# A change to a kernel

A Trainium2 kernel in raw Bass. Each change is traced through the code before it is run; then its result is given, and at the end why.

## The inputs

From the reference program:

~~~python
D_MODEL = 1024
BATCH = 1
SEQ = 256
DEPTH = 2
GRID_W = 64
CTX_LEN = 256
Q_BLOCK = 128
ROPE_THETA = 10000.0
NORM_EPS = 1e-6
GQA_HEADS = 6
GQA_KV_HEADS = 2
GQA_GROUP = GQA_HEADS // GQA_KV_HEADS
HEAD_DIM = 64
MLA_HEADS = 6
MLA_NOPE = 64
MLA_ROPE = 32
MLA_QK = MLA_NOPE + MLA_ROPE
MLA_V = 64
MLA_Q_RANK = 256
MLA_KV_RANK = 128
POOL_WINDOWS = (2, 4, 8, 16)
POOL_GROUPS = len(POOL_WINDOWS)
POOL_GROUP_DIM = 64
POOL_WIDTH = POOL_GROUPS * POOL_GROUP_DIM
MIX_WIDTH = GQA_HEADS * HEAD_DIM + MLA_HEADS * MLA_V + POOL_WIDTH
IN_SIZES = (GQA_HEADS * HEAD_DIM, GQA_KV_HEADS * HEAD_DIM, GQA_KV_HEADS * HEAD_DIM,
            MLA_Q_RANK, MLA_KV_RANK, MLA_ROPE, POOL_WIDTH)
IN_WIDTH = sum(IN_SIZES)
D_FF = 4 * D_MODEL
N_MOD = 6
A_HEADS = 8
A_HEAD_DIM = 64
A_V_DIM = 2 * A_HEAD_DIM
A_WIDTH = A_HEADS * A_V_DIM
B_HEADS = 8
B_QK_DIM = 64
B_V_DIM = 128
B_WIDTH = B_HEADS * B_V_DIM
CONV_WIDTH = 4
CHUNK = 64
EPS = 1e-6
NEG_INIT = -1e30
D_IN = sum(SPLITS)
def setup_inputs(seed=0):
    out = dict(first_inputs(seed))
    for name, value in second_inputs(seed + 1).items():
        if name != "x":
            out[name + "_2"] = value
    return out
def setup_inputs(seed=0):
    import zlib
    import numpy as np
    out = dict(_drawn_inputs(seed))
    spreads = {}
    factors = {'g_q_gqa': 8.0,
     'g_k_gqa': 8.0,
     'g_cq': 8.0,
     'g_ckv': 6.669,
     'g_q_mla': 8.0,
     'g_k_mla': 8.0,
     'ls_pool': 2.789,
     'norm_g_2': 4.148,
     'q_norm_g_2': 8.0,
     'k_norm_g_2': 8.0,
     'lambda_qk_2': 2.895,
     'attn_norm_g_2': 8.0,
     'conv_b_2': 7.731,
     'igate_b_2': 64.0,
     'mlstm_norm_g_2': 8.0}
    for name, (base, spread) in spreads.items():
        noise = np.random.default_rng([zlib.crc32(name.encode()), seed]).standard_normal(out[name].shape)
        drawn = base * np.exp(spread * noise) if base else spread * noise
        out[name] = __import__('jax').numpy.asarray(drawn.astype(out[name].dtype))
    for name, factor in factors.items():
        out[name] = (out[name] * factor).astype(out[name].dtype)
    return out
~~~

## The kernel

This version passes the check below. Parts that the changes do not touch are left out, as marked.

~~~python
import math
from contextlib import ExitStack
import numpy as np
import concourse.bass as bass
from concourse import mybir
F32 = mybir.dt.float32
F32R = mybir.dt.float32r
BF16 = mybir.dt.bfloat16
I32 = mybir.dt.int32
ALU = mybir.AluOpType
ACT = mybir.ActivationFunctionType
AX_X = mybir.AxisListType.X
P = 128
D = 1024
KC = D // P
SEQ = 256
CTX = 256
TOK = CTX + SEQ
LAT = CTX
DEPTH = 2
# ... lines 21 to 24 left out
MH, MNOPE, MROPE, MV = 6, 64, 32, 64
# ... lines 26 to 41 left out
MS_LAG = 1
# ... lines 43 to 52 left out
RA = {"b_mod": 0, "g1": 48, "g2": 56, "ls": 64, "gq": 66, "gk": 67, "gcq": 68, "gckv": 70, "gqm": 71, "gkm": 72,
      "cctx": 73, "clat": 81}
NRA = 89
RB = {"g": 0, "gq": 8, "gk": 9, "ga": 10, "gm": 11, "cb": 12, "cw": 20, "ib": 52, "fb": 53, "lam": 54}
# ... lines 57 to 107 left out
def two_pi_parts():
    left, parts = 2 * math.pi, []
    for bits in (2.0 ** -5, 2.0 ** -13, 2.0 ** -21):
        part = math.floor(left / bits) * bits
        parts.append(part)
        left -= part
    return parts + [left]
def units_a(i):
    if i:
# ... lines 117 to 123 stand in the diff
    u += [(f"vm{t}", "copy", [2 + t % 2]) for t in range(4)]
    return u
def units_b():
    return [(f"aq{c}", "norm", [c % 4]) for c in range(8)] + [(f"ak{c}", "norm", [c % 4]) for c in range(8)]
ROPED = ("q0", "q1", "q2", "k")
# ... lines 129 to 146 left out
        for name, kind, banks in units:
# ... lines 148 to 254 left out
def tanh_order():
    order, late = [], None
    for name, c in MID:
        if name in ("az", "bz"):
            order.append((name, c))
        if late is not None:
            order.append(("bqk", late))
# ... lines 262 to 264 left out
def granules_of(i):
    g = []
    for name, _, n in mlp_slots(i):
        for m in range(4):
# ... lines 269 to 274 stand in the diff
    b = ("b", l)
    before = []
    for name, n in BEFORE:
        if name == "bif":
            before += [((name, l, 0), 0, None), ((name, l, 0), 1, (b, name))]
            continue
# ... lines 281 to 287 left out
    after = [((name, l, n), m, (b, name, 4 * n + m)) for name in AFTER for n in range(2) for m in range(4)]
# ... lines 289 to 300 left out
        for j, key in enumerate(mlp_slots(i)):
# ... lines 302 to 318 left out
def program(nc, A, out):
# ... lines 320 to 323 left out
    with ExitStack() as ctx:
# ... lines 325 to 331 left out
        def rounded_view(name, shape):
            return nc.alloc_sbuf_tensor_at(name + "_r", shape, F32R, offset=place[name])
# ... lines 334 to 340 left out
        hT = sb("hT", [P, KC, TOK])
        ring = sb("ring", [P, RING, KC, SLOT])
        big = sb("big", [P, 16384])
# ... lines 344 to 353 left out
        mod = sb("mod", [P, DEPTH, 48, 2])
# ... lines 355 to 357 left out
        nt = sb("nt", [P, 2, 512])
        rs = sb("rs", [P, 2, SEQ])
        pb = sb("pb", [P, 3, 512])
        pT = sb("pT", [P, 2, 4, SEQ])
# ... lines 362 to 371 left out
        IDENT = cc("ident")
# ... lines 373 to 378 left out
        big_r = rounded_view("big", [P, 16384])
        h_hi, h_lo = hT_r, big_r[:, 2 * KC * TOK:3 * KC * TOK].rearrange("p (k t) -> p k t", k=KC)
# ... lines 381 to 433 left out
        norms = rounded_view("nt", [P, KC, P])[:, :, :], rounded_view("rstd", [P, KC, P])[:, :, :]
        buffers = {("mlp", "third"): pair(over(3)), ("b", "h"): (hT_r[:, :, SEQ:SEQ + P], hT_r[:, :, SEQ + P:TOK]), ("b", "end"): pair(over(7)),
                   ("b", "spare"): spare, ("b", "norms"): norms, ("b", "mqk"): pair(over(4))}
# ... lines 437 to 442 stand in the diff
        th = w_ukv[:, 0, 0:2 * SEQ].rearrange("p (a t) -> p a t", a=2)
        gates = w_uq[0:8, :, :, :].rearrange("p a b c -> p (a b c)")[:, 0:9 * SEQ].rearrange("p (a t) -> p a t", a=9)
        y_tok = ring[:, 0, 0:4, :].rearrange("p a b -> p (a b)").rearrange("p (t d) -> p t d", t=2)
        posf = pb[:, 2, 0:SEQ]
        mod_acc = pT[:, :, :, :].rearrange("p a b c -> p a (b c)").rearrange("p a (s c) -> p a s c", s=2)
        posi = pT[:, 0, 0, :].bitcast(I32)
# ... lines 449 to 460 left out
        lo_ready = sem("lo_ready")
# ... lines 462 to 468 left out
        modA_made = sem("modA_made")
        modB_made = sem("modB_made")
# ... lines 471 to 475 left out
        h_ready = sem("h_ready")
# ... lines 477 to 513 left out
        def bank(key):
            return ps[:, use[key][0], :]
        def await_bank(eng, key):
            b, n = use[key]
            eng.wait_ge(filled[b], n + 1)
# ... lines 519 to 522 left out
        def drain(ins, key):
            ins.then_inc(drained[use[key][0]], 1)
        def await_drained(eng, key):
            b, n = use[key]
            eng.wait_ge(drained[b], n + 1)
# ... lines 528 to 563 left out
        granules, gran_bufs, gran_before, gran_cap = [], [], [], []
        first_gran = {}
        user = {}
        def phase(name, gs, bufs):
            first_gran[name] = len(granules)
            for j, g in enumerate(gs):
                buf = bufs(j)
                gran_before.append(user.get(buf))
                user[buf] = len(granules)
# ... lines 573 to 578 stand in the diff
        for l in range(DEPTH):
            before, mid, after = granules_b(l)
            n_before, n_after = len(before), len(before) + len(mid)
# ... lines 582 to 586 left out
        gran_no = {(key, m): n for n, (key, m, _) in enumerate(granules)}
        gran_of = {product: n for n, (_, _, product) in enumerate(granules) if product}
        gran_release, n_used = [], 0
        for _, _, product in granules:
            if product:
                b, n = use[product]
                gran_release.append((filled[b], n + 1))
            else:
                n_used += 1
                gran_release.append((gran_used, n_used))
        def split_views(g):
            key, m, _ = granules[g]
# ... lines 599 to 604 stand in the diff
            return (raw,) + tuple(x.rearrange("p (k a) c -> p k a c", a=4) for x in gran_bufs[g])
        def split_by(key):
# ... lines 607 to 612 stand in the diff
        slot_release = []
        for key in slots:
# ... lines 615 to 621 stand in the diff
        def sum_slot(k, T):
            return sq[:, 0 if k == 0 else 1 + (k - 1) % 2, 0:T]
        summed_at = {}
# ... lines 625 to 627 left out
        for fam in ("a", "b"):
            for i in range(DEPTH):
# ... lines 630 to 638 left out
                for key, chunks, applied in order:
# ... lines 640 to 647 left out
                    if key == (("a", 1), "n1"):
                        nt_total += KC
                        b, n = use[tag, "p1", 0]
                        rstd_release.append((drained[b], n + 1))
                    elif applied is not None:
                        rstd_release.append((drained[use[applied][0]], use[applied][1] + 1))
# ... lines 654 to 699 left out
        def _(sp):
            sp.dma_start(IDENT, A["consts"][:, 0:P]).then_inc(ident_landed, 16)
# ... lines 702 to 705 left out
            def source(key):
# ... lines 707 to 724 left out
            for n, key in enumerate(slots):
# ... lines 726 to 732 left out
                if n >= RING:
                    sp.wait_ge(*slot_release[n - RING])
# ... lines 735 to 740 left out
        def _(pool):
# ... lines 742 to 776 left out
            for i in range(DEPTH):
                tag = ("a", i)
                sets = range(2) if i == 0 else range(1, 2)
                s0, s1 = sets[0], 2
# ... lines 781 to 788 left out
                await_drained(pool, (tag, "p0", 0))
                await_drained(pool, (tag, "p1", 0))
# ... lines 791 to 856 left out
        def _(pe):
# ... lines 858 to 860 left out
            def start_bank(key):
                b, n = use[key]
                assert seen[b] == n, (key, b, n, seen[b])
                seen[b] += 1
                if n:
                    pe.wait_ge(drained[b], n)
                return ps[:, b, :]
            def fill(ins, key):
                ins.then_inc(filled[use[key][0]], 1)
# ... lines 870 to 874 left out
            tr = nc.tensor.transpose
# ... lines 876 to 896 left out
            def mean_squares(tag, name):
                parts, t0, T, dsts, _, ones, _, _ = unit_of(tag, name)
                squares((tag, name, "ms"), ones, parts, T, len(dsts))
            def rotate(tag, name):
                parts, t0, T, dsts, _, _, _, (rot, _, _) = unit_of(tag, name)
                key = (tag, name, "rot")
                b = start_bank(key)
                lat = dsts[0] if tag[0] == "b" else dsts[0][:, LAT - t0:]
# ... lines 905 to 911 stand in the diff
                    elif j - n < len(tail):
# ... lines 913 to 923 stand in the diff
                pe.wait_ge(rows_landed[s], 16 * sum(1 for row in param_rows() if row[0] == s))
                b = start_bank(("prm", s))
                n = NRA if s < DEPTH else NRB
                fill(tr(b[:, 0:n], prow[0:n, s, :], cc("ident", n, n)), ("prm", s))
# ... lines 928 to 938 left out
            def mod_products(n, ks):
# ... lines 940 to 942 left out
                for k in ks:
                    strip = slice(32 * (k % 4), 32 * (k % 4) + 32)
# ... lines 945 to 961 left out
            source = [None]
            def await_chunk(k):
                if source[0]:
                    sem_, before, step = source[0]
# ... lines 966 to 968 left out
            def split_product(n, hi, lo, T, order=tuple(range(KC))):
                key = granules[n][2]
                b = start_bank(key)
                pe.wait_ge(lo_ready, n + 1)
                w_hi, w_lo = gran_bufs[n]
                for j, k in enumerate(order):
                    await_chunk(j)
                    mm(b[:, 0:T], w_hi[:, k, :], hi(k), start=(j == 0), stop=False)
                    mm(b[:, 0:T], w_hi[:, k, :], lo(k), start=False, stop=False)
                    last = mm(b[:, 0:T], w_lo[:, k, :], hi(k), start=False, stop=(j == KC - 1))
                fill(last, key)
            def split_products_in_step(n0, hi, lo, T, third=False):
                keys = [granules[n0 + g][2] for g in range(2 + third)]
                banks = [start_bank(key) for key in keys]
                def chunk(g, k):
                    w_hi, w_lo = gran_bufs[n0 + g]
                    b = banks[g][:, 0:T]
                    mm(b, w_hi[:, k, :], hi(k), start=(k == 0), stop=False)
                    mm(b, w_hi[:, k, :], lo(k), start=False, stop=False)
                    last = mm(b, w_lo[:, k, :], hi(k), start=False, stop=(k == KC - 1))
                    if k == KC - 1:
                        fill(last, keys[g])
                pe.wait_ge(lo_ready, n0 + 2)
                for k in range(KC):
                    await_chunk(k)
                    chunk(0, k)
                    chunk(1, k)
                    if third and k == 1:
                        pe.wait_ge(lo_ready, n0 + 3)
                    if third and k % 2 and k < KC - 1:
                        chunk(2, k // 2)
                for k in range(KC // 2 - 1, KC if third else 0):
                    chunk(2, k)
# ... lines 1002 to 1007 left out
            h_seen = [0]
            pooled_seen = [0]
            ru = [0]
            for i in range(DEPTH):
# ... lines 1012 to 1017 left out
                else:
                    summed_squares((tag, "n1"), TOK)
                    w = slot(("win", i, 2))
                    for c in range(2):
                        cols = slice(MROPE + P * c, MROPE + P * (c + 1))
# ... lines 1023 to 1031 left out
                    fill(last, (tag, "shifted"))
                if i == 0:
                    mod_column(MOD_ORDER[0])
                    mod_column(MOD_ORDER[1])
# ... lines 1036 to 1043 stand in the diff
                    def w_slot(n):
                        if n not in held:
                            held[n] = slot(("win", i, n))
# ... lines 1047 to 1052 stand in the diff
                        plain_product((tag, name, 0), w_slot(0), 3 * P, P, full, TOK)
                    elif name == "cq":
                        for c in range(2):
                            plain_product((tag, name, c), w_slot(1), P * (1 + c), P, lat, TOK - t0)
                    elif name == "ckv":
                        plain_product((tag, name, 0), w_slot(1), 3 * P, P, full, TOK)
                    elif name == "v":
# ... lines 1060 to 1066 left out
                    elif name == "kr":
                        b, w = start_bank((tag, name, 0)), w_slot(2)
                        for k in range(KC):
                            strip = slice(32 * (k % 4), 32 * (k % 4) + 32)
# ... lines 1071 to 1075 left out
                    if name[:2] == "qm":
# ... lines 1077 to 1080 left out
                        await_drained(pe, (tag, "cq", 1))
# ... lines 1082 to 1085 left out
                    elif name[:2] == "km":
                        h = int(name[2:])
                        b = start_bank((tag, name, 0))
                        await_drained(pe, (tag, "ckv", 0))
                        await_drained(pe, (tag, "kr", 0))
# ... lines 1091 to 1093 left out
                    elif name[:2] == "vm":
# ... lines 1095 to 1097 left out
                        fill(mm(b[:, 0:MH * MV].rearrange("p (h c) -> p h c", h=MH), ckvT[:, t * P:(t + 1) * P], wv,
                                start=True, stop=True), (tag, name, 0))
                run_units(tag, units_a(i) + units_m(i), main)
                sets, groups = sets_of(i), groups_of(i)
# ... lines 1102 to 1108 stand in the diff
                    if j < steps:
                        pair, s = groups[j // 2]
                        if pair[0] == GQ and s == 0 and j % 2 == 0:
# ... lines 1112 to 1114 left out
                        q0, tiles = sets[s][0] + j % 2 * P, sets[s][1]
                        banks = [start_bank((tag, "s", 2 * j + e)) for e in range(2)]
# ... lines 1117 to 1197 left out
            for l in range(DEPTH):
                tag = ("b", l)
                def tokens_granule(name, n, m, x_hi, x_lo):
                    keys = [(tag, name, 2 * n + t) for t in range(2)]
                    banks = [start_bank(key) if m == 0 else bank(key) for key in keys]
                    g = gran_no[(name, l, n), m]
                    pe.wait_ge(lo_ready, g + 1)
# ... lines 1205 to 1248 left out
                def gates_granule(g):
# ... lines 1250 to 1252 left out
                    pe.wait_ge(lo_ready, n + 1)
# ... lines 1254 to 1268 left out
                for step in range(STEPS):
                    first, others = mid_of(step)
# ... lines 1271 to 1279 left out
                    if 0 <= p < 2 * NH2 and not odd:
# ... lines 1281 to 1287 left out
                        vt = av_tok if p < NH2 else mv_tok
# ... lines 1289 to 1350 left out
        def _(act):
# ... lines 1352 to 1365 left out
            def square_summed(key, k, last, t0):
                T = TOK - t0
# ... lines 1368 to 1371 left out
            def reciprocal_root(key, parts, T, width):
# ... lines 1373 to 1379 left out
                act_fn(nt[0:parts, n % 2, 0:T], r, ACT.Square).then_inc(rstd_ready, 1)
# ... lines 1381 to 1393 left out
            def hi_to(n):
                for g in range(n_hi[0], n):
                    n_slot = slot_no[granules[g][0]]
                    act.wait_ge(slot_landed[n_slot % RING], landed_at[n_slot])
                    if gran_before[g] is not None:
                        act.wait_ge(*gran_release[gran_before[g]])
# ... lines 1400 to 1419 stand in the diff
                        act_fn(hT[:, k, s * SEQ:(s + 1) * SEQ], nt[:, k % 2, s * SEQ:(s + 1) * SEQ], ACT.Identity,
                               bias=mod[:, i, which + k, s:s + 1]).then_inc(h_ready, 1)
            def gained(l, k):
                act_fn(g_hi[l][:, k, :], xT[:, k, LAT:TOK], ACT.Copy, scale=gain(DEPTH + l, RB["g"] + k))\
                    .then_inc(g_hi_ready, 1)
            def late_reduced(j, s):
# ... lines 1426 to 1430 left out
                drain(last, key)
            def unshifted(k):
                if k == 0:
                    act.wait_ge(modA_made, 2)
                act_fn(ahead[:, k, :], xT[:, k, LAT:TOK], ACT.Copy, scale=amod[:, 1, 0, k, 1:2]).then_inc(ahead_made, 1)
            def mod_row_copied(n):
                key = (("a", 0), "modrow", n)
# ... lines 1438 to 1455 stand in the diff
                        elif name == "kr":
                            await_bank(act, (tag, name, 0))
                            drain(act_fn(krT[:, :], bank((tag, name, 0))[:, :], ACT.Copy), (tag, name, 0))
                        elif name in ("p0", "p1"):
                            i = tag[1]
                            s0 = 0 if i == 0 else 1
                            await_bank(act, (tag, name, 0))
                            act.wait_ge(padded, i + 1)
                            drain(act_fn(upad[:, int(name[1]), s0:2, PAD:PAD + SEQ],
                                         bank((tag, name, 0))[:, 0:(2 - s0) * SEQ].rearrange("p (s t) -> p s t", t=SEQ),
                                         ACT.Copy), (tag, name, 0))
                        elif name[:2] == "vm":
# ... lines 1468 to 1475 stand in the diff
                tag = ("a", i)
                t0 = t0_of(i)
                s0 = t0 // SEQ
# ... lines 1479 to 1487 left out
                if i == 0:
                    act.wait_ge(tables_reduced, 2)
# ... lines 1490 to 1497 stand in the diff
                if i == 0:
                    for n in MOD_UNITS.values():
# ... lines 1500 to 1503 left out
                o0 = first_gran["wout", i]
                def mix_rounded(k, made):
                    await_drained(act, (tag,) + made)
                    act_fn(mix_hi[k][:, t0:TOK], mixT[:, k, t0:TOK], ACT.Copy).then_inc(mix_hi_ready, 1)
# ... lines 1508 to 1510 left out
                for j in range(steps + 2):
                    if j >= 2:
# ... lines 1513 to 1516 left out
                        for e in range(2):
                            key = (tag, "t", 2 * j - 4 + e)
                            await_bank(act, key)
                            drain(act_fn(weights_T(g, e)[:, 0:tiles, qt * P:(qt + 1) * P],
                                         bank(key)[:, 0:tiles * P].rearrange("p (j q) -> p j q", j=tiles), ACT.Copy), key)
                    if j < steps:
                        keys = sets[groups[j // 2][1]][1] * P
                        for u in (2 * j, 2 * j + 1):
# ... lines 1525 to 1528 left out
                            drain(act_fn(weights(u)[:, 0:keys], bank((tag, "s", u))[:, 0:keys], ACT.Exp, bias=st[:, 2:3],
# ... lines 1530 to 1557 left out
                for g in range(g0, g1):
# ... lines 1559 to 1570 left out
                    if key[1] == "up":
# ... lines 1572 to 1577 left out
                        drain(act_fn(f, bank(key)[:, 0:TOK - t0], ACT.Relu), key)
                        await_drained(act, key)
                        link(act_fn(f, f, ACT.Square))
                        act_fn(hid_hi[:, k, t0:TOK], f, ACT.Copy).then_inc(hid_ready, 1)
# ... lines 1582 to 1585 left out
            for l in range(DEPTH):
# ... lines 1587 to 1593 left out
                drain(act_fn(small[:, 0:2], bank((tag, "lam"))[:, 0:2], ACT.Exp), (tag, "lam"))
                for k in range(KC):
# ... lines 1596 to 1599 left out
                    act_fn(hb1_hi[:, k, :], nt[:, k % 2, 0:SEQ], ACT.Copy).then_inc(h_hi_ready, 1)
# ... lines 1601 to 1603 left out
                drain(act_fn(small[:, 20:22], roots, ACT.Copy), (tag, "roots"))
                await_drained(act, (tag, "roots"))
                for n in range(4):
# ... lines 1607 to 1609 left out
                    drain(act_fn(av_tok[:, t, half * 512:(half + 1) * 512], bank(key)[:, :], ACT.Copy,
# ... lines 1611 to 1616 left out
                def tokens_copy(name, dst):
                    for n in range(4):
# ... lines 1619 to 1624 left out
                        drain(act_fn(dst[:, t, half * 512:(half + 1) * 512], bank((tag, name, n))[:, :], ACT.Copy),
                              (tag, name, n))
                await_bank(act, (tag, "bif"))
# ... lines 1628 to 1631 left out
                act_fn(gates[0:8, 2, :], gates[0:8, 2, :], ACT.Ln, bias=epsc[0:8, 1:2]).then_inc(gln_ready, 1)
# ... lines 1633 to 1639 left out
                def projected(name, c):
# ... lines 1641 to 1643 left out
                    if name == "bqk":
# ... lines 1645 to 1647 left out
                        drain(act_fn(mqkT[:, c, :], bank(key)[:, 0:SEQ], ACT.Identity,
                                     scale=gain(DEPTH + l, RB["cw"] + 8 * (TAPS - 1) + c),
                                     bias=gain(DEPTH + l, RB["cb"] + c)), key)
                    elif name in ("az", "bz"):
                        tanh_of((name, c), bank(key)[:, 0:SEQ], 0.5)
                    else:
                        dst = {"bo": gbzT, "ga": tgaT, "gb": tgbT}[name]
                        drain(act_fn(dst[:, c, :], bank(key)[:, 0:SEQ], ACT.Tanh, scale=0.5), key)
# ... lines 1656 to 1659 left out
                def u_rounded(c):
                    act.wait_ge(u_summed, 8 * l + c + 1)
                    act_fn(u_hi[:, c, :], tgaT[:, c, :], ACT.Copy).then_inc(u_hi_ready, 1)
                for step in range(STEPS):
                    first, others = mid_of(step)
# ... lines 1665 to 1674 left out
                    if 0 <= p < 2 * NH2 and not odd:
# ... lines 1676 to 1685 left out
                        drain(act_fn(on[:, p % 2, :, :], bank(key)[:, 0:SEQ].rearrange("p (i f) -> p i f", i=2), ACT.Copy), key)
                    if step < UNITS:
# ... lines 1688 to 1693 left out
                        if p < NH2:
                            act.wait_ge(nmax_ready, exps + l * 2 * NH2 + u + 1)
                            for r in range(2):
                                key = (tag, "sw"[r], u)
                                drain(act_fn(pb[:, u % 3, r * SEQ:r * SEQ + keys], bank(key)[:, 0:keys], ACT.Exp,
                                             bias=st[:, 2 + r:3 + r], accum_out=st[:, 4 + r:5 + r]), key)
                        else:
# ... lines 1701 to 1704 left out
                            drain(act_fn(pb[:, u % 3, SEQ:SEQ + keys], bank(key)[:, 0:keys], ACT.Exp,
                                         bias=gcol[:, i, h:h + 1]), key)
                    for name, c in first:
                        projected(name, c)
                    if step == 3:
# ... lines 1710 to 1712 left out
                        drain(act_fn(gcol[:, 2:4, :], bank(key)[:, 16:32].rearrange("p (a h) -> p a h", a=2), ACT.Exp), key)
# ... lines 1714 to 1731 left out
        def _(dve):
# ... lines 1733 to 1742 left out
            def params_copied(s):
# ... lines 1744 to 1746 left out
                drain(V.tensor_copy(prm[:, s, 0:n], bank(key)[:, 0:n]), key)
# ... lines 1748 to 1751 left out
            V.tensor_copy(ident_bf[:, :], IDENT).then_inc(consts_made, 1)
            for t, g in X_ORDER:
                if (t, g) == (2, 0):
                    params_copied(0)
                if (t, g) == (2, 1):
                    cols = prm[:, 0, RA["cctx"]:RA["clat"] + KC].rearrange("p (a k) -> p a k", a=2)
# ... lines 1758 to 1763 left out
                drain(V.tensor_copy(xT[:, 4 * g:4 * g + 4, t * P:(t + 1) * P],
# ... lines 1765 to 1794 left out
            def mod_row_copied(n):
                key = (("a", 0), "modrow", n)
                await_bank(dve, key)
                drain(V.tensor_copy(mod_row(n), bank(key)[:, :]), key)
            def mod_biased(i, j0, j1, key):
# ... lines 1800 to 1802 left out
                bias = prm[:, i, RA["b_mod"] + j0:RA["b_mod"] + j1].unsqueeze(2).to_broadcast([P, n, 2])
                drain(V.tensor_tensor(mod[:, i, j0:j1, :], bank(key)[:, 0:2 * n].rearrange("p (j s) -> p j s", s=2), bias,
# ... lines 1805 to 1811 left out
            def late_partial(j, q):
# ... lines 1813 to 1816 left out
                for k in (2 * q, 2 * q + 1):
                    for s in range(2):
# ... lines 1819 to 1821 left out
                        else:
                            dve.wait_ge(dve_chain, chain[0] if k == KC - 1 and s or k % 2 == 0 else chain[0] - 1)
                            ins = V.scalar_tensor_tensor(acc, w, c, acc, ALU.mult, ALU.add)
# ... lines 1825 to 1832 left out
            def newton(key, parts, T, width):
# ... lines 1834 to 1837 left out
                drain(V.scalar_tensor_tensor(r2, bank(key)[0:parts, 0:T], width * EPS, r2, ALU.add, ALU.mult), key)
# ... lines 1839 to 1841 left out
            hs = [0]
# ... lines 1843 to 1846 left out
            def lo_to(n):
                for g in range(n_lo[0], n):
                    dve.wait_ge(hi_ready, g + 1)
# ... lines 1850 to 1861 stand in the diff
                if k in (0, 2):
                    mod_row_copied(k // 2)
                if k in (2, 4):
                    n = k // 2 - 1
                    mod_biased(0, 4 * n, 4 * n + 4, ("modcol", n))
            def modulated_norm(i, which, s0, shifts=False):
                t0 = s0 * SEQ
                n = newton((("a", i), "n2" if which else "n1"), P, TOK - t0, D)
# ... lines 1870 to 1877 stand in the diff
                        last = V.scalar_tensor_tensor(nt[:, k % 2, s * SEQ:(s + 1) * SEQ], xT[:, k, s * SEQ:(s + 1) * SEQ],
                                                      amod[:, i, which, k, s:s + 1],
# ... lines 1880 to 1890 stand in the diff
            def shift_products(k0, k1):
                n = slot_no["win", 1, 2]
                dve.wait_ge(slot_landed[n % RING], landed_at[n])
                for k in range(k0, k1):
                    w, c = ring[:, n % RING, k, MROPE:MROPE + 2 * P], mod[:, 1, k, 1:2]
# ... lines 1896 to 1900 left out
            def apply_norm(tag, name):
                parts, t0, T, dsts, gains, _, width, _ = unit_of(tag, name)
                n = newton((tag, name, "ms"), parts, T, width)
                for c, (dst, g) in enumerate(zip(dsts, gains)):
                    key = (tag, name, c)
                    await_bank(dve, key)
                    drain(V.scalar_tensor_tensor(dst, bank(key)[0:parts, 0:T], g, rstd[0:parts, n % 2, 0:T], ALU.mult,
                                                 ALU.mult), key)
            def sine_product(tag, name):
# ... lines 1910 to 1915 left out
                drain(V.tensor_tensor(rs[0:parts, n % 2, :], bank(key)[0:parts, 0:SEQ], sin[0:parts, :], ALU.mult), key)
                n_rot[0] += 1
            def run_units(tag, units):
                pend = []
# ... lines 1920 to 1925 stand in the diff
                    if len(pend) > 2 and pend[-3]:
                        sine_product(tag, pend[-3])
                if tag[0] == "b":
                    lo_to(gran_no[("bv", tag[1], 0), 0] + 2)
# ... lines 1930 to 1932 left out
            def residual(key, m, i, gate, s0):
                await_bank(dve, key)
                t0 = s0 * SEQ
                for s in range(s0, 2):
                    cols = slice(s * SEQ, (s + 1) * SEQ)
                    last = V.scalar_tensor_tensor(xT[:, m, cols], bank(key)[:, s * SEQ - t0:(s + 1) * SEQ - t0],
                                                  mod[:, i, gate + m, s:s + 1], xT[:, m, cols], ALU.mult, ALU.add)
                drain(last, key)
# ... lines 1941 to 1949 left out
            def mix_rest():
# ... lines 1951 to 1953 left out
                cols = slice(t0_of(i), TOK)
                V.tensor_tensor(hT_r[:, k, cols], mixT[:, k, cols], mix_hi[k][:, cols].bitcast(F32), ALU.subtract)\
                    .then_inc(mix_ready, 1)
            for i in range(DEPTH):
                tag = ("a", i)
                s0 = t0_of(i) // SEQ
# ... lines 1960 to 1971 left out
                if i:
                    dve.wait_ge(padded, i + 1)
                    for c in range(2):
                        key = (tag, f"p{c}", 0)
                        await_bank(dve, key)
                        drain(V.tensor_tensor(upad[:, c, 1, PAD:PAD + SEQ], bank(key)[:, 0:SEQ], rstd[:, root % 2, LAT:TOK],
# ... lines 1978 to 1983 left out
                for j in range(steps + 3):
# ... lines 1985 to 2008 left out
                    if 0 <= c < 2:
                        key = (tag, "pool", c)
                        await_bank(dve, key)
                        cols = slice(s0 * SEQ, TOK)
                        drain(V.tensor_scalar(mixT[:, 6 + c, cols], bank(key)[:, cols], gain(i, RA["ls"] + c), None,
                                              ALU.mult), key)
                    g, odd = divmod(j - 4, 2)
                    if 0 <= g < len(groups) and not odd:
                        pair, s = groups[g]
                        q0 = sets[s][0]
# ... lines 2019 to 2026 left out
                        drain(last, key)
# ... lines 2028 to 2051 left out
                for g in range(g0, g1):
# ... lines 2053 to 2075 left out
                    if i == 0 and (j, q) == (N_LATE + 1, 0):
                        bias = prm[:, 1, RA["b_mod"]:RA["b_mod"] + 48].unsqueeze(2).to_broadcast([P, 48, 2])
# ... lines 2078 to 2082 left out
            for l in range(DEPTH):
# ... lines 2084 to 2090 left out
                for k in range(KC + 2):
                    if k in AHEAD_REST:
                        lo_to(first_gran["b", l] + 4 + AHEAD_REST.index(k))
                    if k >= 2:
                        h_his[0] += 1
                        dve.wait_ge(h_hi_ready, h_his[0])
                        V.tensor_tensor(hb1_lo[:, k - 2, :], nt[:, k % 2, 0:SEQ], hb1_hi[:, k - 2, :].bitcast(F32),
                                        ALU.subtract).then_inc(h_ready, 1)
# ... lines 2099 to 2179 left out
                for step in range(STEPS):
                    first, others = mid_of(step)
# ... lines 2182 to 2275 left out
~~~

## The check

Each version is built for the chip and then run in the instruction-level simulator with its race detector on. The run must end, and the outputs must be finite and agree with the reference within bounds. A version can fail by a data race, a semaphore race, a deadlock, NaN or inf, wrong values, a read of memory that it has not written, or a refusal by the build. The simulator fills memory that was never written with NaN and refuses most reads of bytes that still belong to an earlier tile.

## Change 1, to the kernel above

~~~diff
--- before.py
+++ after.py
@@ -117,7 +117,16 @@
         return [("k", "norm", [3]), ("q0", "norm", [2]), ("q1", "norm", [0]), ("q2", "norm", [1]), ("cq", "norm", [3, 2]),
                 ("ckv", "norm", [0]), ("v", "copy", [1]), ("kr", "copy", [3])]
     return [("q0", "norm", [0]), ("q1", "norm", [1]), ("q2", "norm", [2]), ("k", "norm", [3]), ("cq", "norm", [0, 1]),
-            ("ckv", "norm", [2]), ("v", "copy", [3]), ("kr", "copy", [3]), ("p0", "copy", [0]), ("p1", "copy", [1])]
+            ("kr", "copy", [2]), ("v", "copy", [3]), ("ckv", "norm", [0]), ("p0", "copy", [1]), ("vt", "copy", [2]),
+            ("p1", "copy", [3])]
+def sums_behind(tag, units):
+    if tag == ("a", 0):
+        first = {0: [], 1: [], 2: [0], 3: [1, 2]}
+    elif tag[0] == "b":
+        first = {0: [], 1: [], 2: [0, 1]}
+    else:
+        first = {}
+    return [first[j] if j in first else [j - MS_LAG] if j else [] for j in range(len(units) + MS_LAG)]
 def units_m(i):
     u = [(f"qm{h}", "norm", [(h + 2) % 4]) for h in range(MH)]
     u += [(f"km{h}", "norm", [h % 4]) for h in range(MH)]
@@ -269,6 +278,11 @@
             key = (("a", i), "up", 4 * n + m) if name == "up" else (("a", i), "down", n % BLOCKS, n // BLOCKS * 4 + m)
             g.append(((name, i, n), m, key))
     return g
+WIN = (("q0", 0, 0, 0), ("q1", 0, 0, 1), ("q2", 0, 0, 2), ("k", 0, 0, 3), ("cq", 0, 1, 1), ("cq", 1, 1, 2), ("v", 0, 1, 0),
+       ("ckv", 0, 1, 3), ("p0", 0, 2, 0), ("p1", 0, 2, 1))
+WIN_BUFS = 3
+def granules_in():
+    return [(("win", 0, n), m, (("a", 0), name, c)) for name, c, n, m in WIN]
 def granules_out(i):
     return [(("wout", i, m // 4), m % 4, (("a", i), "wout", m)) for m in range(KC)]
 def granules_b(l):
@@ -437,6 +451,11 @@
         for r, o in enumerate((13376, 8192, 10240)):
             v = big_r[:, o:o + 2 * KC * P].rearrange("p (a k c) -> p a k c", a=2, k=KC)
             buffers["out", r] = (v[:, 0], v[:, 1])
+        for r, v in enumerate((big_r[:, 4608:4608 + 2 * KC * P], big_r[:, 13376:13376 + 2 * KC * P],
+                               rounded_view("pT", [P, 2 * KC * P])[:, :])):
+            v = v.rearrange("p (a k c) -> p a k c", a=2, k=KC)
+            buffers["win", r] = (v[:, 0], v[:, 1])
+        vT = big[:, 7680:7680 + TOK]
         for r in range(MLP_BUFS):
             buffers["mlp", r] = (gran[:, r, 0], gran[:, r, 1])
         ot = rs
@@ -573,6 +592,7 @@
                 granules.append(g)
                 gran_bufs.append(buffers[buf])
                 gran_cap.append(first_gran[name] + len(gs))
+        phase("win", granules_in(), lambda j: ("win", j % WIN_BUFS))
         for i in range(DEPTH):
             phase(("wout", i), granules_out(i), lambda j: ("out", OUT_BUFS[j]))
             phase(("mlp", i), granules_of(i), lambda j: ("mlp", "third" if j == 2 else (j + (j > 2)) % MLP_BUFS))
@@ -599,6 +619,8 @@
             raw = ring[:, slot_no[key] % RING, :, :]
             if key[0] == "bif":
                 return (raw[:, :, m * NH2:m * NH2 + P],) + gran_bufs[g]
+            if key == ("win", 0, 2):
+                return (raw[:, :, MROPE + m * P:MROPE + (m + 1) * P],) + gran_bufs[g]
             if key[0] not in ("av", "bv"):
                 return (raw[:, :, m * P:(m + 1) * P],) + gran_bufs[g]
             raw = raw[:, 2 * m:2 * m + 2, :].rearrange("p k (a c) -> p k a c", c=P)
@@ -607,6 +629,8 @@
             n = gran_of[key]
             if key[1] == "wout":
                 return first_gran["wout", key[0][1]] + OUT_SPLIT[key[2]]
+            if granules[n][0][0] == "win":
+                return min(n + 1 + WIN_BUFS, gran_cap[n])
             if key[0][0] == "a":
                 return min(n + 1 + MLP_BUFS + (key[1] == "up" and key[2] < 2), gran_cap[n])
             return min(n + 1 + B_BUFS, gran_cap[n])
@@ -615,7 +639,7 @@
             if key[0] == "mod" and key[1] == 1:
                 slot_release.append((late_used, 2 * key[2] + 2))
             elif (key, 1) in gran_no:
-                slot_release.append((lo_ready, gran_no[(key, 1 if key[0] == "bif" else 3)] + 1))
+                slot_release.append((lo_ready, gran_no[(key, 1 if key[0] == "bif" or key == ("win", 0, 2) else 3)] + 1))
             else:
                 b, n = use[last_product(key)]
                 slot_release.append((filled[b], n + 1))
@@ -905,7 +929,7 @@
                 await_drained(pe, (tag, name, 0))
                 fill(mm(b[0:parts, 0:SEQ], rot, lat, start=True, stop=True), key)
             def run_units(tag, units, main, tail=()):
-                n, in_step = len(units), tag[0] == "b"
+                n, sums = len(units), sums_behind(tag, units)
                 for j in range(n + ROT_LAG):
                     if j < n:
                         main(units[j][0])
@@ -913,11 +937,9 @@
                         tail[j - n]()
                     if 0 <= j - ROT_LAG and is_roped(units[j - ROT_LAG][0]):
                         rotate(tag, units[j - ROT_LAG][0])
-                    if in_step and j in (1, 2):
-                        for name, _, _ in units[0:2 * (j - 1)]:
-                            mean_squares(tag, name)
-                    elif 0 <= j - MS_LAG < n and units[j - MS_LAG][1] == "norm":
-                        mean_squares(tag, units[j - MS_LAG][0])
+                    for u in sums[j] if j < len(sums) else ():
+                        if units[u][1] == "norm":
+                            mean_squares(tag, units[u][0])
                     if tag == ("a", 0) and j < n and units[j][0] in MOD_UNITS:
                         mod_products(MOD_UNITS[units[j][0]], range(KC))
             def params_transposed(s):
@@ -1036,8 +1058,8 @@
                     for n in MOD_ORDER[2:]:
                         mod_products(n, range(KC))
                         mod_column(n)
-                source[0] = (h_ready, h_seen[0], 2)
-                h_seen[0] += 2 * KC
+                source[0] = (h_ready, h_seen[0], 2 if i else 1)
+                h_seen[0] += 2 * KC if i else KC
                 t0 = t0_of(i)
                 held = {}
                 def main(name):
@@ -1047,6 +1069,27 @@
                         return held[n]
                     lat = lambda k: hT[:, k, t0:TOK]
                     full = lambda k: hT[:, k, :]
+                    if i == 0 and name in ("q0", "q1", "q2", "k", "cq", "v", "ckv", "kr", "p0", "p1", "vt"):
+                        h, rest = (lambda k: h_hi[:, k, :]), (lambda k: h_lo[:, k, :])
+                        if name == "q0":
+                            split_products_in_step(first_gran["win"], h, rest, TOK, True)
+                        elif name == "kr":
+                            b, w = start_bank((tag, name, 0)), w_slot(2)
+                            for k in range(KC):
+                                strip = slice(32 * (k % 4), 32 * (k % 4) + 32)
+                                mm(b[strip, :], w[:, k, 0:MROPE], hT[:, k, :], start=(k < 4), stop=False)
+                                last = mm(b[strip, :], w[:, k, 0:MROPE], h_lo[:, k, :].bitcast(F32), start=False, stop=(k >= 4))
+                            fill(last, (tag, name, 0))
+                        elif name == "vt":
+                            b = start_bank((tag, name, 0))
+                            await_drained(pe, (tag, "v", 0))
+                            for t in range(4):
+                                last = tr(b[:, t * P:(t + 1) * P], vT[:, t * P:(t + 1) * P], IDENT)
+                            fill(last, (tag, name, 0))
+                        elif name not in ("q1", "q2"):
+                            for c in range(2 if name == "cq" else 1):
+                                split_product(gran_of[tag, name, c], h, rest, TOK)
+                        return
                     if name[0] == "q" and len(name) == 2:
                         plain_product((tag, name, 0), w_slot(0), P * int(name[1]), P, lat, TOK - t0)
                     elif name == "k":
@@ -1102,7 +1145,7 @@
                 steps = 2 * len(groups)
                 s0 = 0 if i == 0 else 1
                 pe.wait_ge(roped, roped_before(tag, 1))
-                await_drained(pe, (tag, "v", 0))
+                await_drained(pe, (tag, "v" if i else "vt", 0))
                 p_base = ru[0]
                 ru[0] += 2 * steps
                 for j in range(steps + 3):
@@ -1400,20 +1443,22 @@
                     raw, hi, _ = split_views(g)
                     act_fn(hi, raw, ACT.Copy).then_inc(hi_ready, 1)
                 n_hi[0] = max(n_hi[0], n)
-            def shift_hi(i, s0):
-                act.wait_ge(modB_made, i + 1)
+            def shift_hi(i, s0, which=24):
+                act.wait_ge(modB_made if which else modA_made, i + 1)
                 for k in range(KC):
+                    if i == which == 0 and k % 4 == 0:
+                        await_drained(act, (("a", 0), "modcol", k // 4))
                     nts[0] += 1
                     act.wait_ge(nt_ready, nts[0])
                     for s in range(s0, 2):
                         last = act_fn(h_hi[:, k, s * SEQ:(s + 1) * SEQ], nt[:, k % 2, s * SEQ:(s + 1) * SEQ],
-                                      ACT.Identity, bias=mod[:, i, 24 + k, s:s + 1])
+                                      ACT.Identity, bias=mod[:, i, which + k, s:s + 1])
                     last.then_inc(h_hi_ready, 1)
+                    if i == which == 0 and k == 1:
+                        hi_to(first_gran["win"] + 3)
             def shift(made, count, i, which, s0, t0):
                 act.wait_ge(made, count)
                 for k in range(KC):
-                    if i == 0 and k % 4 == 0:
-                        await_drained(act, (("a", 0), "modcol", k // 4))
                     nts[0] += 1
                     act.wait_ge(nt_ready, nts[0])
                     for s in range(s0, 2):
@@ -1438,18 +1483,23 @@
                 await_bank(act, key)
                 drain(act_fn(mod_row(n), bank(key)[:, :], ACT.Copy), key)
             def run_units(tag, units):
-                n = len(units)
+                n, sums = len(units), sums_behind(tag, units)
                 for j in range(n + MS_LAG):
                     if j < n:
                         name, kind, banks = units[j]
+                        if tag == ("a", 0) and kind == "copy" and (tag, name, 0) in gran_of:
+                            await_bank(act, (tag, name, 0))
+                            hi_to(split_by((tag, name, 0)))
                         if kind == "norm":
                             parts, t0, T, dsts, _, _, _, _ = unit_of(tag, name)
                             for c in range(len(dsts)):
                                 await_bank(act, (tag, name, c))
-                                if tag[0] == "b":
+                                if (tag, name, c) in gran_of:
                                     hi_to(split_by((tag, name, c)))
                                 square(bank((tag, name, c))[0:parts, 0:T], parts, T)
-                        elif name == "v":
+                        elif name == "v" and tag[1] == 0:
+                            drain(act_fn(vT, bank((tag, name, 0))[:, :], ACT.Copy), (tag, name, 0))
+                        elif name in ("v", "vt"):
                             await_bank(act, (tag, name, 0))
                             drain(act_fn(v_tok[:, :, :], bank((tag, name, 0))[:, :].rearrange("p (t c) -> p t c", t=4),
                                          ACT.Copy), (tag, name, 0))
@@ -1468,8 +1518,10 @@
                             await_bank(act, (tag, name, 0))
                             drain(act_fn(vm_tok[:, int(name[2:]), :], bank((tag, name, 0))[:, 0:MH * MV], ACT.Copy),
                                   (tag, name, 0))
-                    if j >= MS_LAG and units[j - MS_LAG][1] == "norm":
-                        name = units[j - MS_LAG][0]
+                    for u in sums[j] if tag[0] == "a" else [j - MS_LAG] if j >= MS_LAG else []:
+                        if units[u][1] != "norm":
+                            continue
+                        name = units[u][0]
                         parts, t0, T, dsts, _, _, width, _ = unit_of(tag, name)
                         reciprocal_root((tag, name, "ms"), parts, T, width)
             for i in range(DEPTH):
@@ -1490,8 +1542,11 @@
                     act_fn(sin2[:, :], pb[:, 1, 0:SEQ], ACT.Sin).then_inc(tables_made, 1)
                     act_fn(cos2[:, :], pb[:, 1, SEQ:2 * SEQ], ACT.Sin).then_inc(tables_made, 1)
                     nc.scalar.preload_act_table_set("natural_log_exp_and_others")
-                shift(modA_made, i + 1, i, 0, 0, 0)
-                if i:
+                if i == 0:
+                    hi_to(first_gran["win"] + 2)
+                    shift_hi(0, 0, 0)
+                else:
+                    shift(modA_made, i + 1, i, 0, 0, 0)
                     await_bank(act, (tag, "shifted"))
                     drain(act_fn(small[:, 24:26], bank((tag, "shifted"))[:, 0:4:2], ACT.Copy), (tag, "shifted"))
                 run_units(tag, units_a(i) + units_m(i))
@@ -1850,12 +1905,12 @@
                     raw, hi, lo = split_views(g)
                     V.tensor_tensor(lo, raw, hi.bitcast(F32), ALU.subtract).then_inc(lo_ready, 1)
                 n_lo[0] = max(n_lo[0], n)
-            def h_rest(i, k, s0):
+            def h_rest(i, k, s0, which=24):
                 h_his[0] += 1
                 dve.wait_ge(h_hi_ready, h_his[0])
                 for s in range(s0, 2):
                     cols = slice(s * SEQ, (s + 1) * SEQ)
-                    last = V.scalar_tensor_tensor(h_lo[:, k, cols], nt[:, k % 2, cols], mod[:, i, 24 + k, s:s + 1],
+                    last = V.scalar_tensor_tensor(h_lo[:, k, cols], nt[:, k % 2, cols], mod[:, i, which + k, s:s + 1],
                                                   h_hi[:, k, cols].bitcast(F32), ALU.add, ALU.subtract)
                 last.then_inc(h_ready, 1)
             def shift_made(k):
@@ -1870,8 +1925,10 @@
                 for k in range(KC):
                     if shifts:
                         shift_made(k)
-                    if which and k >= 2:
-                        h_rest(i, k - 2, s0)
+                    if (which or i == 0) and k >= 2:
+                        if not which and k < 4:
+                            lo_to(first_gran["win"] + k)
+                        h_rest(i, k - 2, s0, 24 if which else 0)
                     if nts[0] >= 2:
                         dve.wait_ge(h_ready, nt_free[nts[0] - 2])
                     for s in range(s0, 2):
@@ -1880,11 +1937,11 @@
                                                       rstd[:, n % 2, s * SEQ - t0:(s + 1) * SEQ - t0], ALU.mult, ALU.mult)
                     last.then_inc(nt_ready, 1)
                     nts[0] += 1
-                    hs[0] += 1 if which else 2
+                    hs[0] += 1 if which or i == 0 else 2
                     nt_free.append(hs[0])
-                if which:
+                if which or i == 0:
                     for k in (KC - 2, KC - 1):
-                        h_rest(i, k, s0)
+                        h_rest(i, k, s0, 24 if which else 0)
                 return n
             nt_free = []
             n_rot = [0]
@@ -1920,6 +1977,10 @@
                 for j, (name, kind, _) in enumerate(units):
                     if tag[0] == "b":
                         lo_to(split_by((tag, units[min(j + MS_LAG, len(units) - 1)][0], 0)))
+                    elif tag == ("a", 0):
+                        name_, _, banks = units[(2, 3, 3, 4)[j] if j < 4 else min(j + MS_LAG, len(units) - 1)]
+                        if (tag, name_, 0) in gran_of:
+                            lo_to(split_by((tag, name_, len(banks) - 1)))
                     if kind == "norm":
                         apply_norm(tag, name)
                     pend.append(name if is_roped(name) else None)
~~~

### Trace

1. The hunks, in order.
- `units_a(0)`: new order and banks: cq [0,1], kr 2, v 3, ckv 0, p0 1, new `vt` 2, p1 3. New `sums_behind`.
- `WIN`, `WIN_BUFS = 3`, `granules_in`: ten granules over ring slots ("win",0,0..2).
- Buffers ("win",0..2): `big_r` 4608:6656, `big_r` 13376:15424, a float32r view of `pT`. `vT = big[:, 7680:8192]`.
- `phase("win", ...)` first, so granules 0..9.
- `split_views`, `split_by`, `slot_release` get win cases.
- PE `run_units` follows `sums`; `h_ready` step 1 for layer 0; layer-0 `main` uses split products, `kr` with two matmuls, `vt` transposes; attention awaits `vt`.
- ACT: `shift_hi(0,0,0)` replaces `shift`, `hi_to` calls, `vT` copy, roots follow `sums`.
- DVE: `h_rest` with `which`, `lo_to` calls, `hs` counts.

2. Granules. Numbers and buffers (j % 3): q0 0/0, q1 1/1, q2 2/2, k 3/0, cq0 4/1, cq1 5/2, v 6/0, ckv 7/1, p0 8/2, p1 9/0. Columns match the old `plain_product` calls: cq at slot 1, m = 1, 2; ckv m = 3; p at `MROPE + m*P`. PE consumes them in unit order q0..q2, k, cq, (kr), v, ckv, p0, (vt), p1, which is 0..9 ascending. `split_by` gives min(n+4, 10).

3. Slot release. Slot 0: `gran_no[(key,3)]+1` = 4. Slot 1: ckv, 8, which is above cq (4,5) and v (6) in DVE order. Slot 2: p1, `lo_ready` ≥ 10. Does `kr`, which reads slot 2 raw on PE, finish first? lo of granule 9 needs hi 9, which waits `gran_release[gran_before[9]]` = filled of granule 6 (v). The v matmuls follow kr's on PE, and the Trainium skill, "PSUM — Partial Sum Buffer", states that matmuls start and complete in program order. The refill is therefore behind kr.

4. `h_ready` counts, layer 0 n1. ACT raises `h_hi_ready` once per k; DVE `h_rest` raises `h_ready` once per k: 8 in all. PE: `source[0] = (h_ready, 0, 1)`, `h_seen += 8`. `nt_free` = 1..8. At k=2 DVE runs `h_rest(0,0)`, then waits `h_ready` ≥ `nt_free[0]` = 1 before overwriting `nt[:,0]`. That increment follows DVE's own read, which followed ACT's `h_hi_ready`. At k=7 it waits for 6, raised by `h_rest(5)` just before. The two tail calls bring the count to 8. Consistent.

5. Start-up cycle? ACT: `hi_to(2)` (needs slot 0 landed; the slot order and `RING` are left out), then k=0,1 shifts, then `hi_to(3)`. DVE: k=2 `lo_to(2)`, k=3 `lo_to(3)`. PE waits `lo_ready` ≥ 2, chunk k on `h_ready`, `lo_ready` ≥ 3 after k=1. DVE's `lo_to(3)` needs `hi_ready` 3, given after ACT k=1, which needs `nt_ready` 2, given at DVE k=1. No loop. Group 2 runs chunks 0,1,2 at k=1,3,5, then `range(3,8)`: all eight, `stop` at 7.

6. `run_units` by hand. `sums`: j0 [], j1 [], j2 [0], j3 [1,2], j4 [3], j5 [4], j6 [5 copy], j8 [7].
- PE j2: ms q0 needs ACT's square of q0. ACT j0: bank q0, `hi_to(4)` needs filled q0; square. Fine.
- PE j3: k needs `lo_ready` 4. DVE j0 looks at units[2]: `lo_to(6)`, needing `hi_ready` 6. ACT gives 5 at j1, 6 at j2 (filled q2), before root q0. Then ms q1, q2.
- DVE j1: units[3], `lo_to(7)` needs ACT j3 `hi_to(7)`: bank k filled, which PE does at j3 with no DVE dependency past `lo_ready` 4. ACT j2's root q0 waits ms q0, issued at PE j2.
- PE j4: cq0 on bank 0 needs q0 drained (DVE j0), cq1 on bank 1 needs q1 drained (DVE j1, after root q1 at ACT j3, after ms q1 at PE j3). Resolves.
- DVE j3: units[4], `split_by(cq,1)` = 9; ACT j4 gives 8 and 9 after the cq fills. Those need DVE j0, j1 only.
- PE j5: kr on bank 2 needs DVE j2. PE j6: v on bank 3 needs DVE j3 apply k, root k at ACT j4 after ms k at PE j4. Resolves.
- DVE j4: units[5] kr, not a granule. j5: v, `lo_to(10)` needs ACT j6 `hi_to(10)` after v filled. PE j7 ckv needs bank 0 drained by DVE j4 and `lo_ready` 8.
- PE j9 vt: bank 2 drained by ACT j5; `await_drained(pe,(tag,"v",0))`. p1 on bank 3 after v's drain.
The ms and rot banks are assigned by the builder of `use` (lines 129 to 254), left out; whether its ms order matches is unseen. The changed ms order is q0, q1, q2, k as before, only later, so `start_bank`'s per-bank assert sees the same ms sequence; rotations sit at `j - ROT_LAG`, value not printed.

7. ACT's `v` copy has no `await_bank` in its branch. The earlier line `if tag == ("a", 0) and kind == "copy" and (tag, name, 0) in gran_of: await_bank(...)` covers it, since v is granule 6. The product now gives v transposed, [128 features, 512 tokens]; `vT` is 512 wide; four fp32 transposes give [tokens, 128] blocks, copied to `v_tok` as `p t c`. `vT` is written by ACT under `big` and read by PE after the drain wait.

8. Aliases in `big`. `h_lo` = 8192:12288. Buffer 0 ends at 6656, `vT` spans 7680:8192, buffer 1 spans 13376:15424 < 16384: disjoint from one another. Buffer 1 equals ("out",0) under another key, so `gran_before` holds no link; the wout split comes at `o0` in attention, after ACT has passed every unit of layer 0, ckv's bank wait included. `pT` holds 2·4·256 = 2048 floats, exactly 2·8·128. It also holds `posi`, consumed in the tables before `tables_reduced`, which ACT waits on ahead of `hi_to`; DVE's lo write follows `hi_ready`. Where `qT`, `kT`, `mod_row` and `upad` sit (lines 381 to 433) is left out; a collision with 4608:6656 cannot be tested.

9. Operands. `kr` reads `hT` (the fp32 name of the bytes ACT wrote as `h_hi`) and `h_lo.bitcast(F32)` against fp32 `w`: both 4-byte, accumulating hi·w + lo·w. `start=(k < 4)` opens each 32-partition strip once, on its first matmul; the skill's PSUM page gives the zero region as bank × written quadrants, so strips do not clear one another. kr has no `await_chunk`, but PE already waited `h_ready` ≥ 8 at j0. The `modcol` waits move into `shift_hi` under `i == which == 0`; `shift` now runs only for i=1, where the removed wait never applied. DVE's `h_rest` reads `mod[:,0,k]`, written by DVE and awaited by ACT before `h_hi_ready`.

10. Family b. ACT keeps `[j - MS_LAG]`; PE's `first = {0: [], 1: [], 2: [0, 1]}` reproduces the old `in_step` lists (j1 empty, j2 units 0:2). Layer 1 of a gets `[j-1]`, as before. Later granule numbers shift by 10 through `first_gran` and `gran_no` on all engines alike.

11. Weighing. No printed line shows an unordered access, a count mismatch or a cycle. The riskiest new access is the refill of slot ("win",0,2) against kr's raw read, closed by `act.wait_ge(*gran_release[gran_before[g]])` for granule 9. Remaining risk lies in unseen placement inside `big` and the unseen bank schedule. The forecast is a pass.

Verdict before the run: it passes the check (chance of passing: 66 in 100).

### Result

The version read memory that it had not written, or went out of bounds.

~~~text
RuntimeError: Attempt to read data for sbuf tensor hT_51 (id: 8) accessed memory that's potentially conflicting with
  - hT_r_79 (line 347, 
~~~

## Trying a fix

The message, cut after "line 347,", refuses a read made under the name `hT` (hT_51, id 8) because the bytes conflict with `hT_r` (hT_r_79). In layer 0, `shift_hi(0, 0, 0)` now replaces `shift`, so ACT writes the modulated chunks to `h_hi`, which is `hT_r`; nothing printed rewrites them under `hT` before the units read them. The new `kr` branch nevertheless multiplies `w[:, k, 0:MROPE]` by `hT[:, k, :]`, the only printed layer-0 unit that still does so. Step 9 took the two names for interchangeable bytes. The repair must read the owning tensor with a 4-byte fp32 type: `h_hi[:, k, :].bitcast(F32)`, as `h_rest` does and as the `h_lo` matmul beside it does. Writing `hT` instead would break the rounded operands of the split products.

~~~diff
--- before.py
+++ after.py
@@ -1078,5 +1078,5 @@
                             for k in range(KC):
                                 strip = slice(32 * (k % 4), 32 * (k % 4) + 32)
-                                mm(b[strip, :], w[:, k, 0:MROPE], hT[:, k, :], start=(k < 4), stop=False)
+                                mm(b[strip, :], w[:, k, 0:MROPE], h_hi[:, k, :].bitcast(F32), start=(k < 4), stop=False)
                                 last = mm(b[strip, :], w[:, k, 0:MROPE], h_lo[:, k, :].bitcast(F32), start=False, stop=(k >= 4))
                             fill(last, (tag, name, 0))
~~~

The `kr` matmul now reads the tensor that ACT wrote, with the same bytes, shape and dtype, so this refusal should go. No count, wait or bank changes. The run stopped early in layer 0, so later faults may have been hidden: the placement of `vT` and of the win buffers inside `big`, or an ordering among the later units. All the printed `lat` and `full` reads of `hT` remain only in layer 1, where `shift` writes `hT`. Chance of passing: 77 in 100.

The patched version passed the check.

The run confirms that the `kr` read of `hT` was the refused access and that nothing else fails the check. The patch only quiets the check: the matmul takes the same bytes, as fp32, behind the same waits (the patched version was not run on a chip). It gives up no overlap and keeps the whole change; no other printed layer-0 read of `hT` needs mending.

## Why change 1 failed

`rounded_view` allocates a second tensor, `name + "_r"`, at `offset=place[name]`, so sharing an address does not make two names one tensor. The deciding rule comes from the check: most reads under one tensor are refused while their bytes belong to another, and this `kr` matmul's read is one of them. Before the change, `shift` wrote `act_fn(hT[:, k, ...])` in layer 0, so writer and reader used one name.

By the code, only the checker objects: both operands are fp32 reads of the same bytes behind the same waits (not run on a chip).

The trace in hindsight. Step 9 stood on the faulty line and passed it: "`kr` reads `hT` (the fp32 name of the bytes ACT wrote as `h_hi`)". It saw the alias, then tested only element size, the `start` flags and ordering.

The printed code gave the warning. The next line reads `h_lo[:, k, :].bitcast(F32)`, and other fp32 reads of rounded data use `hi.bitcast(F32)` and `h_hi[:, k, cols].bitcast(F32)`. Step 7 named both the writer and the reader of `vT`; step 9 did not ask whether the two sides of `hT` used one tensor.

Step 11's "Remaining risk lies in unseen placement" therefore missed a printed fault. The counts of steps 2 and 4 hold, and the patched version leaves them as they were. One slip in step 6 had no effect: "only later" holds for q0 and q1 alone, since with `MS_LAG = 1` the sums of q2 and k already ran at j = 3 and j = 4.

To carry over. When a change moves a write or a read from one tensor to another whose bytes overlap it, such as a float32r view, list every read that follows a write to those bytes. Check that each read uses the tensor last written, bitcast if needed, and not the other name.
